# Rescheduling the attention-to-merge hand-over and the tail of the expert-retrieval phase, with a reworked index sum

A Trainium2 kernel in raw Bass, reviewed for correctness before it was run.

## The reference

~~~python
import jax, jax.numpy as jnp
from jax import lax
import numpy as np
D_MODEL = 1024
BATCH = 1
SEQ = 1024
DEPTH = 1
ATT_HEADS = 8
ATT_HEAD_DIM = 64
ATT_WIDTH = ATT_HEADS * ATT_HEAD_DIM
Q_BLOCK = 128
FORGET_BIAS_CENTER = 2.0
GM_GROUPS = 4
GM_GROUP_DIM = 128
GM_WIDTH = GM_GROUPS * GM_GROUP_DIM
GM_CHUNK = 128
PEER_HEADS = 8
PEER_KEY_DIM = 256
PEER_HALF = PEER_KEY_DIM // 2
N_KEYS = 128
N_EXPERTS = N_KEYS * N_KEYS
PEER_TOPK = 16
PEER_TOK_BLOCK = 128
IN_COLS = 3 * ATT_WIDTH + ATT_HEADS + 2 * GM_WIDTH + 2 * D_MODEL
SPLIT_POINTS = (ATT_WIDTH, 2 * ATT_WIDTH, 3 * ATT_WIDTH, 3 * ATT_WIDTH + ATT_HEADS,
                3 * ATT_WIDTH + ATT_HEADS + 2 * GM_WIDTH,
                3 * ATT_WIDTH + ATT_HEADS + 2 * GM_WIDTH + D_MODEL)
EPS = 1e-6
kernel_name = "fox_gmlp_peer_adaln_hybrid"
def rmsnorm(x, g):
    xf = x.astype(jnp.float32)
    y = xf * lax.rsqrt(jnp.mean(xf * xf, axis=-1, keepdims=True) + EPS)
    return (y * g.astype(jnp.float32)).astype(x.dtype)
def layernorm(x, g):
    xf = x.astype(jnp.float32)
    mu = jnp.mean(xf, axis=-1, keepdims=True)
    var = jnp.mean(jnp.square(xf - mu), axis=-1, keepdims=True)
    return ((xf - mu) * lax.rsqrt(var + EPS) * g.astype(jnp.float32)).astype(x.dtype)
def modulate(h, shift, scale):
    return h * (1.0 + scale[:, None, :]) + shift[:, None, :]
def fox_attention(q, k, v, log_f):
    B, S, H, Dh = q.shape
    nb = S // Q_BLOCK
    cum = jnp.cumsum(log_f.astype(jnp.float32), axis=1)
    cum_k = jnp.transpose(cum, (0, 2, 1))
    k_pos = jnp.arange(S)
    q_blocks = q.reshape(B, nb, Q_BLOCK, H, Dh).transpose(1, 0, 2, 3, 4)
    cq_blocks = cum_k.reshape(B, H, nb, Q_BLOCK).transpose(2, 0, 1, 3)
    starts = jnp.arange(nb) * Q_BLOCK
    scale = ATT_HEAD_DIM ** -0.5
    def one_block(args):
        q_blk, cq_blk, start = args
        s = jnp.einsum('bqhd,bkhd->bhqk', q_blk, k).astype(jnp.float32) * scale
        s = s + cq_blk[..., :, None] - cum_k[..., None, :]
        q_pos = start + jnp.arange(Q_BLOCK)
        causal = q_pos[:, None] >= k_pos[None, :]
        s = jnp.where(causal[None, None], s, -jnp.inf)
        p = jax.nn.softmax(s, axis=-1).astype(v.dtype)
        return jnp.einsum('bhqk,bkhd->bqhd', p, v)
    out = lax.map(one_block, (q_blocks, cq_blocks, starts))
    return out.transpose(1, 0, 2, 3, 4).reshape(B, S, H * Dh)
def gmlp_spatial_gating(z, ln_g, w_s, b_s):
    B, S, _ = z.shape
    u, v = jnp.split(z, 2, axis=-1)
    v = layernorm(v, ln_g)
    nc = S // GM_CHUNK
    v = v.reshape(B, nc, GM_CHUNK, GM_GROUPS, GM_GROUP_DIM)
    tril = jnp.tril(jnp.ones((GM_CHUNK, GM_CHUNK), dtype=bool))
    w = jnp.where(tril[None], w_s, jnp.zeros_like(w_s))
    mixed = jnp.einsum('gts,bcsgd->bctgd', w, v) + b_s.T[None, None, :, :, None]
    return u * mixed.reshape(B, S, GM_WIDTH)
def peer(h, w_query, sub_keys, expert_u, expert_v):
    B, S, D = h.shape
    n = B * S
    hf = h.reshape(n, D)
    q = (hf @ w_query).reshape(n, PEER_HEADS, 2, PEER_HALF)
    scores = jnp.einsum('nhpd,hpkd->nhpk', q, sub_keys).astype(jnp.float32)
    s_top, i_top = lax.top_k(scores, PEER_TOPK)
    cand_s = (s_top[:, :, 0, :, None] + s_top[:, :, 1, None, :]).reshape(n, PEER_HEADS, PEER_TOPK * PEER_TOPK)
    cand_i = (i_top[:, :, 0, :, None] * N_KEYS + i_top[:, :, 1, None, :]).reshape(n, PEER_HEADS, PEER_TOPK * PEER_TOPK)
    best_s, best_pos = lax.top_k(cand_s, PEER_TOPK)
    idx = jnp.take_along_axis(cand_i, best_pos, axis=-1)
    gates = jax.nn.softmax(best_s, axis=-1).astype(h.dtype)
    nblk = n // PEER_TOK_BLOCK
    def one_block(args):
        h_blk, idx_blk, g_blk = args
        u = jnp.take(expert_u, idx_blk, axis=0)
        act = jax.nn.gelu(jnp.einsum('thkd,td->thk', u, h_blk))
        vv = jnp.take(expert_v, idx_blk, axis=0)
        return jnp.einsum('thk,thkd->td', g_blk * act, vv)
    out = lax.map(one_block, (hf.reshape(nblk, PEER_TOK_BLOCK, D),
                              idx.reshape(nblk, PEER_TOK_BLOCK, PEER_HEADS, PEER_TOPK),
                              gates.reshape(nblk, PEER_TOK_BLOCK, PEER_HEADS, PEER_TOPK)))
    return out.reshape(B, S, D)
def setup_inputs(seed: int = 0) -> dict:
    key = jax.random.key(seed)
    ks = jax.random.split(key, 20)
    nrm = jax.random.normal
    L, D = DEPTH, D_MODEL
    return {
        "x": nrm(ks[0], (BATCH, SEQ, D), jnp.float32),
        "c": nrm(ks[1], (BATCH, D), jnp.float32),
        "w_mod": nrm(ks[2], (L, D, 6 * D), jnp.float32) * (0.5 * D ** -0.5),
        "b_mod": nrm(ks[3], (L, 6 * D), jnp.float32) * 0.02,
        "norm1_g": 1.0 + 0.05 * nrm(ks[4], (L, D), jnp.float32),
        "w_in": nrm(ks[5], (L, D, IN_COLS), jnp.float32) * D ** -0.5,
        "b_forget": FORGET_BIAS_CENTER + 0.5 * nrm(ks[6], (L, ATT_HEADS), jnp.float32),
        "ln_v_g": 1.0 + 0.05 * nrm(ks[7], (L, GM_WIDTH), jnp.float32),
        "w_spatial": nrm(ks[8], (L, GM_GROUPS, GM_CHUNK, GM_CHUNK), jnp.float32) * GM_CHUNK ** -0.5,
        "b_spatial": 1.0 + 0.1 * nrm(ks[9], (L, GM_GROUPS, GM_CHUNK), jnp.float32),
        "w_branch_a": nrm(ks[10], (L, ATT_WIDTH, D), jnp.float32) * ATT_WIDTH ** -0.5,
        "w_branch_b": nrm(ks[11], (L, GM_WIDTH, D), jnp.float32) * GM_WIDTH ** -0.5,
        "w_out": nrm(ks[12], (L, D, D), jnp.float32) * D ** -0.5,
        "norm2_g": 1.0 + 0.05 * nrm(ks[13], (L, D), jnp.float32),
        "w_query": nrm(ks[14], (L, D, PEER_HEADS * PEER_KEY_DIM), jnp.float32) * D ** -0.5,
        "sub_keys": nrm(ks[15], (L, PEER_HEADS, 2, N_KEYS, PEER_HALF), jnp.float32) * PEER_HALF ** -0.5,
        "expert_u": nrm(ks[16], (L, N_EXPERTS, D), jnp.float32) * D ** -0.5,
        "expert_v": nrm(ks[17], (L, N_EXPERTS, D), jnp.float32) * PEER_HEADS ** -0.5,
        "final_g": 1.0 + 0.05 * nrm(ks[18], (D,), jnp.float32),
    }
def reference(x, c, w_mod, b_mod, norm1_g, w_in, b_forget, ln_v_g, w_spatial, b_spatial,
              w_branch_a, w_branch_b, w_out, norm2_g, w_query, sub_keys, expert_u, expert_v,
              final_g):
    B, S, D = x.shape
    for l in range(DEPTH):
        mod = jax.nn.silu(c) @ w_mod[l] + b_mod[l]
        sh1, sc1, g1, sh2, sc2, g2 = jnp.split(mod, 6, axis=-1)
        h = modulate(rmsnorm(x, norm1_g[l]), sh1, sc1)
        proj = h @ w_in[l]
        q, k, v, f_logit, z, gate_a, gate_b = jnp.split(proj, SPLIT_POINTS, axis=-1)
        log_f = jax.nn.log_sigmoid(f_logit + b_forget[l])
        y_a = fox_attention(q.reshape(B, S, ATT_HEADS, ATT_HEAD_DIM),
                            k.reshape(B, S, ATT_HEADS, ATT_HEAD_DIM),
                            v.reshape(B, S, ATT_HEADS, ATT_HEAD_DIM), log_f)
        y_b = gmlp_spatial_gating(jax.nn.gelu(z), ln_v_g[l], w_spatial[l], b_spatial[l])
        merged = (jax.nn.sigmoid(gate_a) * (y_a @ w_branch_a[l])
                  + jax.nn.sigmoid(gate_b) * (y_b @ w_branch_b[l]))
        x = x + g1[:, None, :] * (merged @ w_out[l])
        h2 = modulate(rmsnorm(x, norm2_g[l]), sh2, sc2)
        x = x + g2[:, None, :] * peer(h2, w_query[l], sub_keys[l], expert_u[l], expert_v[l])
    return rmsnorm(x, final_g)
_drawn_inputs = setup_inputs
def setup_inputs(seed=0):
    import zlib
    import numpy as np
    out = dict(_drawn_inputs(seed))
    spreads = {}
    factors = {'b_mod': 3.358,
     'norm1_g': 4.522,
     'b_forget': 2.716,
     'ln_v_g': 8.0,
     'b_spatial': 4.318,
     'norm2_g': 14.066}
    for name, (base, spread) in spreads.items():
        noise = np.random.default_rng([zlib.crc32(name.encode()), seed]).standard_normal(out[name].shape)
        drawn = base * np.exp(spread * noise) if base else spread * noise
        out[name] = __import__('jax').numpy.asarray(drawn.astype(out[name].dtype))
    for name, factor in factors.items():
        out[name] = (out[name] * factor).astype(out[name].dtype)
    return out
~~~

## The kernel before

This version passed the check below.

Parts that the change does not touch are left out, as marked.

~~~python
from contextlib import ExitStack
import concourse.bass as bass
from concourse import mybir
F32 = mybir.dt.float32
F32R = mybir.dt.float32r
BF16 = mybir.dt.bfloat16
F16 = mybir.dt.float16
U32 = mybir.dt.uint32
ALU = mybir.AluOpType
ACT = mybir.ActivationFunctionType
AX = mybir.AxisListType
P = 128
D = 1024
SEQ = 1024
KD = D // P
TT = SEQ // P
HALF = 512
NH, DH = 8, 64
AW = NH * DH
GG, GD = 4, 128
GW = GG * GD
PH, TOPK, NKEYS = 8, 16, 128
PHALF = 128
NEXP = NKEYS * NKEYS
EPS = 1e-6
CW = 256
COL_K, COL_V, COL_F = AW, 2 * AW, 3 * AW
COL_U = 3 * AW + NH
COL_GV = COL_U + GW
COL_GATE = COL_U + 2 * GW
GATHERED = 3
DENSE = SEQ - GATHERED * P
HD = DENSE // 2
NEG = -1e30
LOWEST = -3.0e38
KB = 1024
BASE = 20992
RETRIEVE = "retrieve"
KEEP = 16512
class Core:
    def __init__(self, nc, ctx):
# ... lines 42 to 44 left out
        self.psum = ctx.enter_context(nc.psum_tensor("psum", [P, 8, HALF], F32))
        self.bank = [self.psum[:, n, :] for n in range(8)]
    def sem(self, name, lasting=False):
        stack, sems = {False: (self.early, self.early_sems), RETRIEVE: (self.second, self.second_sems)}.get(lasting, (None, None))
        s = (stack or self.ctx).enter_context(self.nc.semaphore(name))
# ... lines 50 to 70 left out
    def dram(self, name, shape, dt=F32):
        return self.nc.dram_tensor(name, shape, dt, kind="Internal").ap()
# ... lines 73 to 159 left out
class Norm:
# ... lines 161 to 168 left out
    ACT_TILES, DVE_TILES = ((0, 1), (4, 5)), ((2, 3), (6, 7))
# ... lines 170 to 194 left out
class Begin:
    FIRST_KEYS = 4
# ... lines 197 to 220 left out
class Middle:
    U = 8
    NC = D // CW
# ... lines 224 to 331 left out
    def split_first_lo(self, dve):
        dve.wait_ge(self.first_split, 1)
        self.nc.vector.tensor_tensor(self.first.lo[:], self.raw[0][:, 4:8], self.first.hi[:].bitcast(F32),
                                     ALU.subtract).then_inc(self.first_split, 1)
    def open_gate(self, act, c, b):
        act.wait_ge(self.gate_in[b], (c + 1) * 16)
        self.nc.scalar.activation(self.gate[b][:], self.gate[b][:], ACT.Sigmoid).then_inc(self.gate_open, 1)
# ... lines 339 to 461 left out
    def merge_ops(self, n):
# ... lines 463 to 474 left out
        return [(n, m, len(ops), out, lhsT, rhs) for m, (lhsT, rhs) in enumerate(ops)]
    def merge(self, pe, ops):
        for n, m, end, out, lhsT, rhs in ops:
            if n == 0 and m == 0:
# ... lines 479 to 533 left out
def front(nc, core, t, x, c_in, small, b_forget, norm, ring, ring_g, w_in, w_mod_first, w_mod_rest, w_spatial, b_spatial,
          h, u_t, gv, v, yb_hi, yb_lo, y, middle, retrieve_ahead):
    staged = [core.at(f"pj_staged{k}", 160 + 2 * k, [P, HALF]) for k in range(4)]
    WM = 3
# ... lines 538 to 549 left out
    FIRST = 4
    wm_first = [core.at(f"gm_wm_first{s}", 80 + 4 * s, [P, D]) for s in range(FIRST)]
    NSMALL = 8 * KD + GG
    R_L = 8 * KD
# ... lines 554 to 566 left out
    ALONE = 2
# ... lines 568 to 573 left out
    GV, F, V, LAST = at_slot["gv"], at_slot["f"], at_slot["v"], len(slots) - 1
    BLOCKS = 4 * KD
# ... lines 576 to 578 left out
    BESIDE = 32
    QK, QK_USES, GATE_SLOTS = V + 1, 8, 2 * D // P
# ... lines 581 to 591 left out
    scored, logits, shifted, exped, scaled, turned_p, weight_raised, weight_lowered, weighed, folded = (
        core.sem(f"at_{n}") for n in ("scored", "logits", "shifted", "exped", "scaled", "turned", "weight_raised",
                                      "weight_lowered", "weighed", "folded"))
    middle.attended, middle.ATTENDED = weighed, NH * 10
    v_split, y_hi, y_lo = (core.sem(f"at_{n}") for n in ("v_split", "y_hi", "y_lo"))
    UNITS, PAIRS = NH * TT, NH * TT // 2
    AHEAD_GATES = 2
# ... lines 599 to 615 left out
    with nc.Block() as block:
        @block.sync
        def _(sp):
# ... lines 619 to 686 left out
            for j in range(4):
                sp.wait_ge(stored[j], 16 * (QK_USES - 2))
            load_head(0)
            sp.wait_ge(gates_ready, 1)
            load_head(1)
            sp.wait_ge(rows_ready, 1)
            sp.dma_start(t.gate_rows.rearrange("g (k p) -> k g p", p=P), rows8[:]).then_inc(gates_stored, 16)
            for j in range(4):
                sp.wait_ge(stored[j], 16 * QK_USES)
            for hd in range(NH):
                for n in (2 * hd + 2, 2 * hd + 3):
                    if n < GATE_SLOTS:
                        load_gate(n)
                if hd + 2 < NH:
                    load_head(hd + 2)
            sp.wait_ge(gates_stored, 16)
            sp.wait_ge(scored, (NH - 1) * TT)
            middle.load_merge(sp, 0)
            sp.wait_ge(scored, UNITS)
            for j in range(2):
                sp.wait_ge(stored[j], 16 * (QK_USES + GATE_SLOTS))
            middle.load_gates(sp, 0, 0)
            sp.wait_ge(logits, UNITS)
            middle.load_gates(sp, 0, 1)
            middle.load_merge(sp, 1)
            middle.sync(sp)
            retrieve_ahead(sp)
            middle.sync_end(sp)
        @block.vector
        def _(dve):
            for s in range(2):
                dve.sem_inc(ring.lo_done[s], 1)
                dve.sem_inc(ring_g.lo_done[s], 1)
            dve.wait_ge(consts, 3)
            nc.vector.tensor_copy(t.ident_bf[:], t.ident[:])
            dve.wait_ge(cols_in, 16)
            nc.vector.tensor_copy(t.lnv[:], t.cols[:, R_L:NSMALL])
            def mod_dot(src, row, col):
                return nc.vector.tensor_tensor_reduce(out=src, in0=src, in1=row[:], scale=1.0, scalar=0.0, op0=ALU.mult, op1=ALU.add,
                                                      accum_out=t.mod[:, col:col + 1])
            def affine_dots(k):
                dve.wait_ge(silu_done, 1)
                dve.wait_ge(pr_wm_in[k % 4], 16 * (1 + k // 4))
                for which in range(2):
# ... lines 731 to 817 left out
            def lower_qk(n, j):
                use = 4 * (n - QK) + j
                dve.wait_ge(qk_hi, use + 1)
                wait(dve, stored[2 + use % 2], 16 * (use // 2))
                nc.vector.tensor_tensor(staged_r[2 + use % 2][:], core.bank[(first[n] + j) % 4], staged_r[use % 2][:].bitcast(F32),
                                        ALU.subtract).then_inc(ring.evicted, 1)
# ... lines 824 to 886 left out
            def lower_v(hd):
                dve.wait_ge(v_split, 2 * hd + 1)
                nc.vector.tensor_tensor(v_halves[hd % 2][:, :, DH:2 * DH], v[:, hd], v_halves[hd % 2][:, :, 0:DH].bitcast(F32),
                                        ALU.subtract).then_inc(v_split, 1)
            def fold(m):
                hd, qt = m // 4, 2 * (pieces(m) - 1)
                dve.wait_ge(folded, 2 * m + 1)
                nc.vector.tensor_tensor(y_t[hd % 2 * DH:(hd % 2 + 1) * DH, hd // 2, qt * P:(qt + 2) * P],
                                        core.bank[6][0:DH, m % 2 * 2 * P:(m % 2 + 1) * 2 * P], rest[:], ALU.add).then_inc(folded, 1)
            def lower_y(n):
                cb, to = y_part(n)
                dve.wait_ge(y_hi, n + 1)
# ... lines 899 to 904 left out
            split_gate(1)
            for m in range(PAIRS):
                more = m + 1 < PAIRS
                if more:
                    shift(2 * m + 2)
                    shift(2 * m + 3)
                lower_weights(m, 0)
                if m == PAIRS - 1:
                    break
                scale(2 * m + 2)
                if m == PAIRS - 2:
                    lower_y(0)
                if m:
                    fold(m - 1)
                scale(2 * m + 3)
                if m % 4 == 0 and m // 4 + 1 < NH:
                    lower_v(m // 4 + 1)
                if m == PAIRS - 3:
                    middle.split_first_lo(dve)
                if m == PAIRS - 2:
                    lower_y(1)
                for r in range(1, pieces(m)):
                    lower_weights(m, r)
                    if r == 1 and m % 4 == 1 and (m + 3) // 2 < GATE_SLOTS:
                        split_gate((m + 3) // 2)
                if m % 4 == 3 and (m + 3) // 2 < GATE_SLOTS:
                    split_gate((m + 3) // 2)
            middle.weigh(dve, 0)
            middle.split_lo(dve, nc.vector, 0)
            fold(PAIRS - 2)
            lower_y(2)
            lower_y(3)
            fold(PAIRS - 1)
            middle.weigh(dve, 1)
            for n in range(4, 8):
                lower_y(n)
            middle.weigh(dve, 2)
            middle.weigh(dve, 3)
            middle.split_lo(dve, nc.vector, 1)
            middle.vector(dve)
        @block.tensor
        def _(pe):
            pe.sem_inc(ring.products, ring.FREE + 1)
            pe.sem_inc(ring_g.products, ring_g.FREE + 1)
            pe.wait_ge(consts, 3)
            def turn(n):
                k, half = norm_units[n]
                norm.scaled(pe, half)
                if n >= 3:
                    pe.wait_ge(norm.affine, n - 2)
                for tt in range(4):
                    last = nc.tensor.transpose(core.bank[4 + n % 3][:, tt * P:(tt + 1) * P],
                                               norm.xn[:, half * 4 + tt, k * P:(k + 1) * P], t.ident[:])
# ... lines 958 to 1011 left out
            def gate_ops(g):
                n, half = g // 2, g % 2
                ops = [(w[:, kb, :], hh[:, kb, half * HALF:(half + 1) * HALF])
                       for w, hh in passes(ring_g.halves[n % 2], h) for kb in range(KD)]
                return [(g, m, len(ops), lhsT, rhs) for m, (lhsT, rhs) in enumerate(ops)]
            def gate(pe, ops):
                for g, m, end, lhsT, rhs in ops:
                    if m == 0:
                        if g % 2 == 0:
# ... lines 1021 to 1066 left out
                for a in range(2):
                    kt = 2 * r + a
                    skip = P if last_one and a else 0
                    to, cols = slice(base + skip, base + 2 * P), slice(2 * a * P, 2 * (a + 1) * P - skip)
                    nc.tensor.matmul(core.bank[6][:, to], v_halves[s][:, kt, :], weight_hi[c % 2][:, cols],
                                     start=r == 0 and a == 0, stop=False, skip_group_check=True)
                    last = nc.tensor.matmul(core.bank[6][0:DH, to], v_halves[s][:, kt, 0:DH], weight_lo[c % 2][:, cols],
                                            start=False, stop=last_one and a == 1, skip_group_check=True)
                last.then_inc(weighed, 1)
            pe.wait_ge(gates_ready, 1)
            pe.wait_ge(read, len(units))
            for g, columns in enumerate((t.mod[:, 2 * KD:3 * KD], t.mod[:, 5 * KD:6 * KD], t.a2[:], t.b2[:])):
                last = nc.tensor.transpose(core.bank[4][0:KD, g * P:(g + 1) * P], columns, t.ident[:])
            last.then_inc(gates_turned, 1)
            gate(pe, gate_ops(0))
            score(0)
            score(1)
            gate(pe, gate_ops(1))
            FILL = {4: (3, 3, 3, 3, 3, 3, 3, 3), 3: (4, 4, 4, 4, 4, 4), 2: (6, 6, 6, 6), 1: (10, 14)}
            due = None
            for m in range(PAIRS):
                if m + 1 < PAIRS:
                    score(2 * m + 2)
                    score(2 * m + 3)
                if m + AHEAD_GATES < 2 * GATE_SLOTS:
                    fill, ops = gate, gate_ops(m + AHEAD_GATES)
                else:
                    k = 2 * (m + AHEAD_GATES - 2 * GATE_SLOTS)
                    fill, ops = middle.merge, middle.merge_ops(k) + middle.merge_ops(k + 1)
                    pe.wait_ge(logits, UNITS - 2 if k == 0 else UNITS)
                at = 0
                for r in range(pieces(m)):
                    turn_weights(m, r)
                    n = FILL[pieces(m)][2 * r]
                    fill(pe, ops[at:at + n])
                    if due:
                        weigh(*due)
                    if m == PAIRS - 1:
                        weigh(m, r)
                    at += n
                    n = FILL[pieces(m)][2 * r + 1]
                    fill(pe, ops[at:at + n])
                    at += n
                    due = (m, r)
            pe.wait_ge(y_hi, 4)
            pe.wait_ge(y_lo, 4)
            middle.merge(pe, middle.merge_ops(4))
            pe.wait_ge(y_hi, 8)
            pe.wait_ge(y_lo, 8)
            middle.tensor(pe)
        @block.scalar
        def _(act):
            for s in range(2):
                act.sem_inc(ring.hi_done[s], 1)
            act.sem_inc(ring.evicted, 4)
            for s in range(2):
                act.sem_inc(ring_g.hi_done[s], 1)
            act.sem_inc(ring_g.evicted, 1)
# ... lines 1125 to 1162 left out
            for n, (kind, col, c, per) in enumerate(slots):
# ... lines 1164 to 1168 left out
                for j in range(per):
# ... lines 1170 to 1191 left out
                    else:
                        use = 4 * c + j
                        wait(act, stored[use % 2], 16 * (use // 2))
                        if use >= 2:
                            act.wait_ge(ring.evicted, at - 1 + ring.FREE)
# ... lines 1197 to 1209 left out
            def evict_gate(r):
                act.wait_ge(ring_g.products, ring_g.produced(r))
                act.wait_ge(stored[r % 2], 16 * (QK_USES + r // 2))
                if r < 2:
                    act.wait_ge(ring.evicted, first[LAST + 1] + ring.FREE)
# ... lines 1215 to 1226 left out
            def raise_v(hd):
                if hd == 0:
                    act.wait_ge(ring.lo_done[LAST % 2], LAST // 2 + 2)
                elif hd == 1:
                    act.wait_ge(v_split, 2)
                    for j in (2, 3):
                        act.wait_ge(stored[j], 16 * QK_USES)
                else:
                    act.wait_ge(weighed, first_piece(4 * hd - 4))
                nc.scalar.activation(v_halves[hd % 2][:, :, 0:DH], v[:, hd], ACT.Copy).then_inc(v_split, 1)
            def copy_rest(m):
                act.wait_ge(weighed, first_piece(m + 1))
                wait(act, folded, 2 * m)
                nc.scalar.activation(rest[:], core.bank[6][DH:2 * DH, m % 2 * 2 * P:(m % 2 + 1) * 2 * P], ACT.Copy).then_inc(folded, 1)
            def raise_y(n):
                cb, to = y_part(n)
                act.wait_ge(folded, 16 * cb + (12 if n == 3 else 16))
# ... lines 1244 to 1252 left out
            for m in range(PAIRS):
                if m + 1 < 2 * GATE_SLOTS:
                    evict_gate(m + 1)
                raise_weights(m, 0)
                if m == PAIRS - 1:
                    break
                exp(2 * m + 2)
                if m == PAIRS - 2:
                    raise_y(0)
                    raise_y(1)
                if m:
                    copy_rest(m - 1)
                exp(2 * m + 3)
                if m % 4 == 0 and m // 4 + 1 < NH:
                    raise_v(m // 4 + 1)
                if m == PAIRS - 3:
                    middle.split_first_hi(act, weighed, first_piece(PAIRS - 4))
                if m == PAIRS - 2:
                    middle.open_gate(act, 0, 0)
                for r in range(1, pieces(m)):
                    raise_weights(m, r)
                    if r == 1 and m % 4 == 1 and (m + 3) // 2 < GATE_SLOTS:
                        split_gate((m + 3) // 2)
                if m % 4 == 3 and (m + 3) // 2 < GATE_SLOTS:
                    split_gate((m + 3) // 2)
            middle.split_hi(act, 0)
            raise_y(2)
            raise_y(3)
            copy_rest(PAIRS - 2)
            raise_y(4)
            copy_rest(PAIRS - 1)
            for n in range(5, 8):
                raise_y(n)
            middle.open_gate(act, 0, 1)
            middle.split_hi(act, 1)
            middle.scalar(act)
        @block.gpsimd
        def _(pool):
            nc.gpsimd.memset(t.ident[:], 0.0).then_inc(idsem, 1)
            nc.gpsimd.memset(t.mask[:], 0.0).then_inc(idsem, 1)
            nc.gpsimd.memset(t.tri[:], 1.0).then_inc(idsem, 1)
            nc.gpsimd.iota(t.iota16[:], pattern=[[1, TOPK]], base=0, channel_multiplier=0,
                           allow_small_or_imprecise_dtypes=True)
            pool.wait_ge(idsem, 3)
            nc.gpsimd.affine_select(out=t.ident[:], in_=t.ident[:], compare_op=ALU.not_equal, fill=1.0, base=0,
                                    pattern=[[-1, P]], channel_multiplier=1).then_inc(consts, 1)
            nc.gpsimd.affine_select(out=t.mask[:], in_=t.mask[:], compare_op=ALU.is_ge, fill=NEG, base=0,
                                    pattern=[[-1, P]], channel_multiplier=1).then_inc(consts, 1)
            nc.gpsimd.affine_select(out=t.tri[:], in_=t.tri[:], compare_op=ALU.is_ge, fill=0.0, base=0,
                                    pattern=[[1, P]], channel_multiplier=-1).then_inc(consts, 1)
            pool.wait_ge(cols_in, 16)
            nc.gpsimd.tensor_scalar(t.scale1[:], t.b_mod[:, KD:2 * KD], 1.0, None, ALU.add)
            pool.drain()
            for k in range(KD):
# ... lines 1307 to 1310 left out
                pool.drain().then_inc(a_ready, 1)
            for use in range(2 * QK_USES):
                c, j = use // 4, use % 4
                rows_at = slice(c * CW + (j % 2) * P, c * CW + (j % 2 + 1) * P)
                pool.wait_ge(qk_hi, use + 1)
                pool.dma_start(t.qk_dram[0, rows_at, (j // 2) * HALF:(j // 2 + 1) * HALF], staged_r[use % 2][:].bitcast(F32)).then_inc(stored[use % 2], 16)
                pool.wait_ge(ring.evicted, first[QK + c] + j + 1 + ring.FREE)
                pool.dma_start(t.qk_dram[1, rows_at, (j // 2) * HALF:(j // 2 + 1) * HALF],
                               staged_r[2 + use % 2][:].bitcast(F32)).then_inc(stored[2 + use % 2], 16)
            for r in range(2 * GATE_SLOTS):
                pool.wait_ge(ring_g.evicted, r + 1 + ring_g.FREE)
                pool.dma_start(t.gate_dram[(r // 2) * P:(r // 2 + 1) * P, (r % 2) * HALF:(r % 2 + 1) * HALF],
                               staged[r % 2][:]).then_inc(stored[r % 2], 16)
            middle.gpsimd(pool)
class Ahead:
    FIRST, IN_HEADS, IN_TAIL = 2, 6, 7
    HEADS = IN_HEADS + IN_TAIL
    EVERY = NKEYS // 8
    EXTRA = 9
    BLOCKS = EVERY + EXTRA
    def __init__(self, nc, core, t, expert_u, expert_u_t, h):
# ... lines 1332 to 1334 left out
        self.dram = core.dram("ahead_dram", [self.BLOCKS, P, 2, HD])
        self.un_in, self.stored = core.sems("ah_un_in", 2, True), core.sems("ah_stored", 2, True)
        self.turned, self.hi_out, self.left, self.lo_out, self.hidden, self.gelued = (
            core.sem(f"ah_{n}", True) for n in ("turned", "hi_out", "left", "lo_out", "hidden", "gelued"))
# ... lines 1339 to 1359 left out
    TAIL_PLACES = (0, 2, 3, 4, 1, 5, 6)
# ... lines 1361 to 1366 left out
    TAIL_LOADS = (1, 2, 3, 0, 4, 5, 6)
# ... lines 1368 to 1400 left out
    def store(self, sp, n, half):
        sp.wait_ge(self.gelued, n * 2 + (half + 3))
        sp.dma_start(self.dram[bass.ds(n, 1), :, half, :].rearrange("a e t -> e (a t)"), self.g[half][:]).then_inc(self.stored[half], 16)
    def turn(self, pe, n, m):
        pe.wait_ge(*self.rows_in(n - self.HEADS))
# ... lines 1406 to 1436 left out
    def lower(self, act, n, m):
        for q in range(2):
            act.wait_ge(self.left, (n - self.HEADS) * 2 + (q + 1))
            self.nc.scalar.activation(self.ut(self.ut_lo, m, q), self.turn_bank[q].rearrange("p (k n) -> p k n", k=4),
                                      ACT.Copy).then_inc(self.lo_out, 1)
    def gelu(self, act, n, half, first=False):
        act.wait_ge(self.hidden, n * 2 + (half + 5))
        if not first:
            act.wait_ge(self.stored[half], n * 16)
        self.nc.scalar.activation(self.g[half][:], self.hide_bank[half][:, 0:HD], ACT.Gelu_apprx_tanh).then_inc(self.gelued, 1)
    def hide_last(self, pe):
# ... lines 1448 to 1450 left out
    def gelu_last(self, act):
        act.wait_ge(self.hidden, self.HEADS * 2 + 4)
        act.wait_ge(self.stored[1], (self.HEADS - 1) * 16)
        _, _, bank, g = self.last
        self.nc.scalar.activation(g[:], bank[:, 0:HD], ACT.Gelu_apprx_tanh).then_inc(self.gelued, 1)
# ... lines 1456 to 1461 left out
def retrieve(block, nc, core, t, ring, begin, w_query, h, pick_i, pick_j, gate, ahead):
# ... lines 1463 to 1466 left out
    NSUM, ROUND = TOPK + 7 * 8 + 8, 1.5 * 2.0 ** 23
# ... lines 1468 to 1482 left out
    HB = P // 2
# ... lines 1484 to 1488 left out
    U = 4
    JOBS, FIRST_JOB = ahead.IN_HEADS, ahead.FIRST
# ... lines 1491 to 1524 left out
    def _(pool):
        pool.sem_inc(ring.lo_done[1], 1)
        ring.split_lo(nc.gpsimd, pool, 1, 0, U)
        def decode(h, s):
# ... lines 1529 to 1560 left out
            for p in range(2):
                hot4 = hot[p].rearrange("p (t k) a -> p t k a", t=TT)
                pool.wait_ge(hot_done, h * 2 + (p + 1))
                nc.gpsimd.tensor_tensor(hot4, hot4, top_f[s][:, :, p, :].unsqueeze(2).to_broadcast([P, TT, TOPK, TOPK]),
# ... lines 1565 to 1619 left out
    def _(act):
# ... lines 1621 to 1629 left out
        def apart_squared(h, p):
            act.wait_ge(apart, h * 2 + (p + 1))
            nc.scalar.activation(hot[p], hot[p], ACT.Square)
            act.drain()
        def one_hot_side(h, p):
            nc.scalar.activation(hot[p], hot[p], ACT.Relu, scale=-1.0, bias=1.0).then_inc(hot_done, 1)
        def one_hot(h):
            for p in range(2):
# ... lines 1638 to 1651 left out
        def chunk(d, exps=None):
# ... lines 1653 to 1668 left out
            queries(d, 2)
            if d == PH - 1:
                ahead.gelu(act, n, 0)
            queries(d, 3)
            score(d, 1)
            if job:
                for half in range(1 if d == PH - 1 else 0, 2):
                    ahead.gelu(act, n, half, first=n == 0)
        chunk(0)
        nc.scalar.activation(t.minus[:], t.ident[:], ACT.Copy, scale=-1.0)
        chunk(1)
        for h in range(PH - 2):
            exponentials(h)
            chunk(h + 2, h)
        ahead.raise_columns(act, JOBS + 3)
        ahead.gelu(act, JOBS, 0)
        exponentials(PH - 2)
        ahead.gelu(act, JOBS, 1)
        apart_squared(PH - 2, 0)
        ahead.gelu(act, JOBS + 1, 0)
        one_hot_side(PH - 2, 0)
        apart_squared(PH - 2, 1)
        ahead.gelu(act, JOBS + 1, 1)
        one_hot_side(PH - 2, 1)
        ahead.gelu(act, JOBS + 2, 0)
        ahead.raise_columns(act, JOBS + 4)
        ahead.raise_columns(act, JOBS + 5)
        ahead.gelu(act, JOBS + 2, 1)
        ahead.raise_columns(act, JOBS + 6)
        ahead.gelu(act, JOBS + 3, 0)
        ahead.gelu(act, JOBS + 3, 1)
        ahead.gelu(act, JOBS + 4, 0)
        exponentials(PH - 1)
        ahead.gelu(act, JOBS + 4, 1)
        ahead.gelu(act, JOBS + 5, 0)
        ahead.gelu(act, JOBS + 5, 1)
        ahead.gelu(act, JOBS + 6, 0)
    @block.vector
    def _(dve):
        def top16(values, rest, top, top_i, then=None):
            for r in range(len(values)):
                nc.vector.max(top[r][:, 0:8], values[r])
            dve.drain()
            for r in range(len(values)):
                nc.vector.max_index(top_i[r][:, 0:8], top[r][:, 0:8], values[r])
                ins = nc.vector.match_replace(rest[r], top[r][:, 0:8], values[r], LOWEST)
# ... lines 1715 to 1757 left out
            nc.vector.tensor_scalar(last_less[:], last_place[:], float(TOPK), 8.0, ALU.is_lt, ALU.mult)
            dve.drain()
            nc.vector.tensor_scalar(last_eighth[:], last_eighth[:], -1.0, 0.0, ALU.add, ALU.max)
            nc.vector.tensor_tensor(last_less[:], last_less[:], last_place[:], ALU.add)
            dve.drain()
            nc.vector.scalar_tensor_tensor(out=a, in0=last_place[:], scalar=-64.0, in1=last_eighth[:], op0=ALU.add, op1=ALU.max)
            dve.drain()
            nc.vector.scalar_tensor_tensor(out=last_less[:], in0=a, scalar=-8.0, in1=last_less[:], op0=ALU.mult, op1=ALU.add)
            dve.drain()
            nc.vector.tensor_scalar(b, last_less[:], -8.0, 0.0, ALU.add, ALU.max)
            dve.drain()
        def conclude(h):
            at = slice(h * TOPK, (h + 1) * TOPK)
            dve.wait_ge(picked, h * 2 + 2)
            nc.vector.tensor_tensor(hots[:, :, 0:8], hots[:, :, 0:8], hots[:, :, 8:16], ALU.add)
            dve.drain()
            nc.vector.tensor_tensor(hots[:, :, 0:4], hots[:, :, 0:4], hots[:, :, 4:8], ALU.add)
            dve.drain()
            for p, pick in enumerate((pick_i, pick_j)):
                nc.vector.tensor_reduce(pick[:, :, at], hot[p].rearrange("p (t k) a -> p t k a", t=TT)[:, :, :, 0:4], AX.X, ALU.add)
            dve.drain().then_inc(concluded, 1)
        def pick_last():
            for p in range(2):
                nc.vector.tensor_tensor(last_hot[:, p], last_ab[:, p].unsqueeze(2).to_broadcast([P, HB, TOPK, 2]),
                                        last_iota[:].unsqueeze(1).to_broadcast([P, HB, TOPK, 2]), ALU.is_equal)
            dve.drain()
            for p in range(2):
                hot5 = last_hot[:, p].rearrange("p (t k) a b -> p t k (a b)", t=TT)
                nc.vector.tensor_tensor(hot5, hot5, last_top[:, :, p].rearrange("p t a b -> p t (a b)").unsqueeze(2).to_broadcast(
                    [P, TT, TOPK // 2, 2 * TOPK]), ALU.mult)
            dve.drain()
        def conclude_last(h):
            at = slice(h * TOPK, (h + 1) * TOPK)
            rows = last_hot[:].rearrange("p q k a b -> p (q k) a b")
            nc.vector.tensor_tensor(rows[:, :, 0:8, :], rows[:, :, 0:8, :], rows[:, :, 8:16, :], ALU.add)
            dve.drain()
            nc.vector.tensor_tensor(rows[:, :, 0:4, :], rows[:, :, 0:4, :], rows[:, :, 4:8, :], ALU.add)
            dve.drain()
            nc.vector.tensor_tensor(rows[:, :, 0:2, :], rows[:, :, 0:2, :], rows[:, :, 2:4, :], ALU.add)
            dve.drain()
            for p, pick in enumerate((pick_i, pick_j)):
                first, second = (last_hot[:, p, :, a, :].rearrange("p (t k) b -> p t k b", t=TT) for a in range(2))
                nc.vector.tensor_tensor(pick[:, :, at].rearrange("p t (k b) -> p t k b", b=2), first, second, ALU.add)
        def normalise():
            dve.wait_ge(exped, PH)
# ... lines 1803 to 1807 left out
        LAST = PH - 1
# ... lines 1809 to 1822 left out
class Scatter:
    G = 16
    def __init__(self, nc, core, t, ahead):
        self.nc, self.core, self.t, self.ahead = nc, core, t, ahead
        G, B = self.G, t.WB
# ... lines 1828 to 1839 left out
        self.copied, self.hot_dve, self.evicted = (core.sem(f"sc_{n}") for n in ("copied", "hot_dve", "evicted"))
        self.stored, self.first_stored = core.sems("sc_stored", 2), core.sem("sc_first_stored")
        self.rows_stored = core.sem("sc_rows_stored")
        self.turned, self.rounded, self.laid, self.based = (
            core.sem(f"sc_{n}") for n in ("turned", "rounded", "laid", "based"))
        self.FIRST_STEPS, self.ROW_STEPS = 4, (TT - GATHERED) * D // (2 * B)
    GATE_SCALE = 2.0 ** 15
    def prepare(self, block, pick_i, pick_j, gate, g_row, g_gate, settled):
# ... lines 1848 to 1872 left out
        def _(act):
# ... lines 1874 to 1880 left out
            ahead.gelu_last(act)
            ahead.gelu(act, self.job(0)[0], 0)
            for g in range(GATHERED):
                nc.scalar.activation(g_gate[:, :, g], gate[:, TT - GATHERED + g, :], ACT.Copy)
# ... lines 1885 to 1891 left out
    def job(self, k):
        return self.ahead.HEADS + k, k % 2
    def pairs(self, v, g):
        return v[:, g * self.G:(g + 1) * self.G].rearrange("p (a b) -> p a b", b=2).unsqueeze(2).to_broadcast(
            [P, self.G // 2, NKEYS, 2])
    def vector(self, dve, then):
        nc = self.nc
        keys = self.iota[:].unsqueeze(1).to_broadcast([P, self.G // 2, NKEYS, 2])
        for g in range(self.GROUPS):
# ... lines 1901 to 1903 left out
            else:
                dve.wait_ge(self.laid, 1)
            nc.vector.tensor_tensor(self.hot_j[s][:], keys, self.pairs(self.jt, g), ALU.is_equal)
            if g == 0:
                dve.wait_ge(self.laid, 2)
            nc.vector.tensor_tensor(self.hot_i[s][:], keys, self.pairs(self.it, g), ALU.is_equal)
            if g == 0:
                dve.wait_ge(self.rounded, 1)
# ... lines 1912 to 1914 left out
            nc.vector.tensor_tensor(self.hot_g[0][s][:], self.hot_j[s][:], self.pairs(self.gp[0], g), ALU.mult)
            nc.vector.tensor_tensor(self.hot_g[1][s][:], self.hot_j[s][:], self.pairs(self.gp[1], g), ALU.mult).then_inc(self.hot_dve, 1)
            then(g)
    def tensor(self, pe, then):
# ... lines 1919 to 1941 left out
    def scalar(self, act, then, between):
        ahead = self.ahead
        for g in range(self.GROUPS):
            tile = g // self.NG
            s = tile % 2
            if g % self.NG == 0 and tile >= 2:
                act.wait_ge(self.stored[s], tile // 2 * 16)
            for q in range(self.G // 4):
                act.wait_ge(self.copied, 4 * g + q + 1)
# ... lines 1951 to 1968 left out
    def stored_first(self, eng):
        eng.wait_ge(self.stored[0], (self.TILES + 1) // 2 * 16)
        eng.wait_ge(self.stored[1], (self.TILES // 2 - 1) * 16)
        eng.wait_ge(self.first_stored, 16)
    def sync(self, sp, then):
# ... lines 1974 to 1988 left out
    def stored_all(self, eng):
        for s in range(2):
            eng.wait_ge(self.stored[s], self.TILES // 2 * 16)
        eng.wait_ge(self.rows_stored, 16)
def experts(block, nc, core, t, expert_u, expert_u_t, expert_v, h, h_rows, acc, g_row, g_gate, ahead, scatter, end):
    PRIME = 24
    NSTEP = NKEYS // 2
    NB = DENSE // t.WB
    NKEPT = 4
    KEPT = NKEPT // 2
    NU = DENSE // P - KEPT
    PERIOD = 4
    PER = 4 * PERIOD - 2
    ROWS = 2 * GATHERED
    SLOTS = 2 * ROWS
# ... lines 2004 to 2012 left out
    LAST = 3
    pre = [core.at(f"ex_pre{k}", kb, [P, HD]) for k, kb in enumerate((-1.375, 94))]
    first_out = [[core.at(f"ex_first{j}{n}", kb + 1.25 * n, [P, HD]) for n in range(4)] for j, kb in enumerate((180, 172))]
    FIRST_TURN = scatter.GROUPS - scatter.NG
    FIRST_PARTS = ((1, 2), (3, 4), (5, 6, 7), (8, 9), (10, 11), (12, 13), (14, 15, 16), (17, 18), (19, 20), (21, 22), (23, 24, 25), (26, 27))
    PEELED = len(FIRST_PARTS) // PERIOD
# ... lines 2019 to 2033 left out
    LATE = NSTEP // PERIOD - 1 - ahead.EXTRA
    LATE_BEFORE = {2: 8, 3: 12, 4: 14, 5: 18, 6: 20}
# ... lines 2036 to 2063 left out
    ORDER = (("share", 0), ("kept", 0), ("share", 1), ("kept", 1), ("share", 2))
# ... lines 2065 to 2089 left out
    NI = NSTEP // PERIOD - 1
    ALL_HIDDEN = NI * PER - 2 * ahead.EXTRA + PER + PRIME
# ... lines 2092 to 2096 left out
    def _(sp):
# ... lines 2098 to 2115 left out
        for half in range(2):
            sp.wait_ge(ahead.stored[half], ahead.BLOCKS * 16)
        scatter.stored_all(sp)
        def step(i, j):
# ... lines 2120 to 2165 left out
    def _(pe):
# ... lines 2167 to 2231 left out
        LATEST = {0: ("hide", 2, -1), 1: ("share", -1, 1), 2: ("share", -1, 2), 3: ("share", -1, 2)}
# ... lines 2233 to 2243 left out
    def _(act):
# ... lines 2245 to 2274 left out
        def upper_block(i, j, e, last=False):
# ... lines 2276 to 2280 left out
            nc.scalar.activation(c_hi_at[LAST if last else c_set(j)][e][:], act_block[:], ACT.Copy).then_inc(c_hi, 2)
        def gelu(i, j, banks):
            for n in range(4):
                if n < units(j):
# ... lines 2285 to 2338 left out
        for half in range(2):
            act.wait_ge(ahead.stored[half], ahead.BLOCKS * 16)
        first_gelu(1, 0)
        for n in (2, 3):
# ... lines 2343 to 2375 left out
    def _(dve):
# ... lines 2377 to 2506 left out
        dve.wait_ge(scatter.first_stored, 16)
        dve.wait_ge(scatter.stored[1], scatter.TILES // 2 * 16)
        for e in range(2):
            weigh_block(0, 2, e)
# ... lines 2511 to 2558 left out
class Finish:
    ORDER = (5, 6, 7, 2, 3, 0, 4, 1)
    LATER = (2, 3, 4)
    ADDED = (5, 6, 2, 7, 3, 0, 4, 1)
# ... lines 2563 to 2581 left out
    def sync(self, sp, values_loaded):
# ... lines 2583 to 2585 left out
        for k, c in enumerate(self.ORDER):
            parts = (slice(0, HALF), slice(HALF, D)) if k == TT - 1 else (slice(0, D),)
            for n, cols in enumerate(parts):
                sp.wait_ge(self.normed, k + n + 1)
                sp.dma_start(self.out[0, c * P:(c + 1) * P, cols], self.weighed(c)[:, cols]).then_inc(self.stored, 16)
        sp.wait_ge(self.stored, (TT + 1) * 16)
    def gpsimd(self, pool):
        pieces = [(c, slice(HALF, D), self.x_later[n]) for n, c in enumerate(self.LATER)]
# ... lines 2594 to 2677 left out
def decoder_layer(nc, x, c, w_mod_first, w_mod_rest, small, w_in, b_forget, w_spatial, b_spatial, w_branch_a, w_branch_b,
          w_out, w_query, sub_keys_t, expert_u, expert_v, final_g, expert_u_t, out):
    with ExitStack() as ctx:
# ... lines 2681 to 2710 left out
        def retrieve_ahead(sp):
            sp.wait_ge(middle.out_products, len(middle.order))
            begin.load_keys(sp, 0)
            ring_q.load(sp, 1, 0, [(0, w_query[0, :, CW:2 * CW])], ahead=True)
# ... lines 2715 to 2733 left out
_INS = ["x", "c", "w_in", "b_forget", "w_spatial", "b_spatial", "w_branch_a", "w_branch_b", "w_out", "w_query", "expert_u", "expert_v", "final_g"]
def kernel(**inputs):
# ... lines 2736 to 2740 left out
    for name in _INS:
        a = np.ascontiguousarray(inputs[name])
        arrays[f"in_{name}"] = a
        args[name] = nc.dram_tensor(f"in_{name}", a.shape, mybir.dt.from_np(a.dtype), kind="ExternalInput").ap()
    columns = np.asarray(inputs["expert_u"])[0].reshape(NKEYS // 2, 2, NKEYS, KD, P).transpose(0, 4, 1, 3, 2)
    arrays["in_expert_u_t"] = np.ascontiguousarray(columns).reshape(NKEYS // 2, P, 2, D)
    args["expert_u_t"] = nc.dram_tensor("in_expert_u_t", (NKEYS // 2, P, 2, D), F32, kind="ExternalInput").ap()
# ... lines 2748 to 2750 left out
    for name, a in (("sub_keys_t", keys), ("w_mod_first", turned[0:2].transpose(1, 2, 0, 3)), ("w_mod_rest", turned[2:6].reshape(4 * KD, P, D)),
                    ("small", small.reshape(-1, P).T)):
        arrays[f"in_{name}"] = np.ascontiguousarray(a)
        args[name] = nc.dram_tensor(f"in_{name}", a.shape, F32, kind="ExternalInput").ap()
    out = nc.dram_tensor("out_dram", (1, SEQ, D), F32, kind="ExternalOutput").ap()
# ... lines 2756 to 2759 left out
~~~

## The change

The change shortens the hand-over from attention to the gated merge. The first gate chunk is loaded once its own blocks are in DRAM. The y halves needed first are raised and lowered inside the last loop trips, and eight merge matmuls are placed between the last two `weigh` calls so the tensor engine has work while bank 6 is drained. In the retrieval tail, Gelu evictions move ahead of the one-hot steps so the hidden banks free sooner. `conclude` replaces its four-wide `tensor_reduce` with one more halving add and a two-operand add.

~~~diff
--- before.py
+++ after.py
@@ -703,13 +703,15 @@
             sp.wait_ge(scored, (NH - 1) * TT)
             middle.load_merge(sp, 0)
             sp.wait_ge(scored, UNITS)
             for j in range(2):
-                sp.wait_ge(stored[j], 16 * (QK_USES + GATE_SLOTS))
+                sp.wait_ge(stored[j], 16 * (QK_USES + GATE_SLOTS // 2 + 2))
             middle.load_gates(sp, 0, 0)
             sp.wait_ge(logits, UNITS)
             middle.load_gates(sp, 0, 1)
             middle.load_merge(sp, 1)
+            for j in range(2):
+                sp.wait_ge(stored[j], 16 * (QK_USES + GATE_SLOTS))
             middle.sync(sp)
             retrieve_ahead(sp)
             middle.sync_end(sp)
         @block.vector
@@ -928,16 +930,18 @@
                     if r == 1 and m % 4 == 1 and (m + 3) // 2 < GATE_SLOTS:
                         split_gate((m + 3) // 2)
                 if m % 4 == 3 and (m + 3) // 2 < GATE_SLOTS:
                     split_gate((m + 3) // 2)
+                if m == PAIRS - 2:
+                    lower_y(2)
+                    lower_y(3)
             middle.weigh(dve, 0)
+            fold(PAIRS - 2)
             middle.split_lo(dve, nc.vector, 0)
-            fold(PAIRS - 2)
-            lower_y(2)
-            lower_y(3)
+            lower_y(4)
             fold(PAIRS - 1)
             middle.weigh(dve, 1)
-            for n in range(4, 8):
+            for n in range(5, 8):
                 lower_y(n)
             middle.weigh(dve, 2)
             middle.weigh(dve, 3)
             middle.split_lo(dve, nc.vector, 1)
@@ -1081,9 +1085,9 @@
             gate(pe, gate_ops(0))
             score(0)
             score(1)
             gate(pe, gate_ops(1))
-            FILL = {4: (3, 3, 3, 3, 3, 3, 3, 3), 3: (4, 4, 4, 4, 4, 4), 2: (6, 6, 6, 6), 1: (10, 14)}
+            FILL = {4: (3, 3, 3, 3, 3, 3, 3, 3), 3: (4, 4, 4, 4, 4, 4), 2: (6, 6, 6, 6), 1: (6, 10)}
             due = None
             for m in range(PAIRS):
                 if m + 1 < PAIRS:
                     score(2 * m + 2)
@@ -1100,11 +1104,13 @@
                     n = FILL[pieces(m)][2 * r]
                     fill(pe, ops[at:at + n])
                     if due:
                         weigh(*due)
+                    at += n
                     if m == PAIRS - 1:
+                        fill(pe, ops[at:at + 8])
                         weigh(m, r)
-                    at += n
+                        at += 8
                     n = FILL[pieces(m)][2 * r + 1]
                     fill(pe, ops[at:at + n])
                     at += n
                     due = (m, r)
@@ -1267,19 +1273,20 @@
                     raise_v(m // 4 + 1)
                 if m == PAIRS - 3:
                     middle.split_first_hi(act, weighed, first_piece(PAIRS - 4))
                 if m == PAIRS - 2:
-                    middle.open_gate(act, 0, 0)
+                    raise_y(2)
                 for r in range(1, pieces(m)):
                     raise_weights(m, r)
                     if r == 1 and m % 4 == 1 and (m + 3) // 2 < GATE_SLOTS:
                         split_gate((m + 3) // 2)
                 if m % 4 == 3 and (m + 3) // 2 < GATE_SLOTS:
                     split_gate((m + 3) // 2)
+                if m == PAIRS - 2:
+                    raise_y(3)
+                    middle.open_gate(act, 0, 0)
+            copy_rest(PAIRS - 2)
             middle.split_hi(act, 0)
-            raise_y(2)
-            raise_y(3)
-            copy_rest(PAIRS - 2)
             raise_y(4)
             copy_rest(PAIRS - 1)
             for n in range(5, 8):
                 raise_y(n)
@@ -1683,18 +1690,18 @@
         ahead.raise_columns(act, JOBS + 3)
         ahead.gelu(act, JOBS, 0)
         exponentials(PH - 2)
         ahead.gelu(act, JOBS, 1)
+        ahead.gelu(act, JOBS + 1, 0)
         apart_squared(PH - 2, 0)
-        ahead.gelu(act, JOBS + 1, 0)
+        ahead.gelu(act, JOBS + 1, 1)
         one_hot_side(PH - 2, 0)
         apart_squared(PH - 2, 1)
-        ahead.gelu(act, JOBS + 1, 1)
+        ahead.gelu(act, JOBS + 2, 0)
         one_hot_side(PH - 2, 1)
-        ahead.gelu(act, JOBS + 2, 0)
         ahead.raise_columns(act, JOBS + 4)
+        ahead.gelu(act, JOBS + 2, 1)
         ahead.raise_columns(act, JOBS + 5)
-        ahead.gelu(act, JOBS + 2, 1)
         ahead.raise_columns(act, JOBS + 6)
         ahead.gelu(act, JOBS + 3, 0)
         ahead.gelu(act, JOBS + 3, 1)
         ahead.gelu(act, JOBS + 4, 0)
@@ -1772,10 +1779,13 @@
             nc.vector.tensor_tensor(hots[:, :, 0:8], hots[:, :, 0:8], hots[:, :, 8:16], ALU.add)
             dve.drain()
             nc.vector.tensor_tensor(hots[:, :, 0:4], hots[:, :, 0:4], hots[:, :, 4:8], ALU.add)
             dve.drain()
+            nc.vector.tensor_tensor(hots[:, :, 0:2], hots[:, :, 0:2], hots[:, :, 2:4], ALU.add)
+            dve.drain()
             for p, pick in enumerate((pick_i, pick_j)):
-                nc.vector.tensor_reduce(pick[:, :, at], hot[p].rearrange("p (t k) a -> p t k a", t=TT)[:, :, :, 0:4], AX.X, ALU.add)
+                pairs = hot[p].rearrange("p (t k) a -> p t k a", t=TT)
+                nc.vector.tensor_tensor(pick[:, :, at], pairs[:, :, :, 0], pairs[:, :, :, 1], ALU.add)
             dve.drain().then_inc(concluded, 1)
         def pick_last():
             for p in range(2):
                 nc.vector.tensor_tensor(last_hot[:, p], last_ab[:, p].unsqueeze(2).to_broadcast([P, HB, TOPK, 2]),
~~~

## The check

The check is the build for the chip, then a run in the instruction-level simulator with its race detector on. The run must end, and the outputs must be finite and agree with the reference within bounds. The ways it can end:

A. it passes
B. a data race: two accesses to the same memory (SBUF, PSUM or DRAM) that nothing orders, a PSUM bank conflict among them
C. a semaphore race: a wait that different increments can meet, or an increment or clear that is not ordered with a wait and can change what the wait sees
D. deadlock or hang: instructions wait on each other for ever, whether the build finds the cycle, the simulator stops, or the run times out
E. NaN or inf turns up in an output or on the way
F. wrong values: finite, but they differ from the reference by more than the check allows
G. a read of memory that was never written or still holds another tile's data, or an access out of bounds
H. the build refuses the kernel: no space, an operand or instruction that the hardware rules do not allow, or a check of the builder such as low-precision accumulation
I. the chip stops the program with an error

## The review, before the run

**Gate store against gate load.** Each `stored[j]` (j = 0, 1) receives 8 q/k completions and then 16 gate completions. The new wait, `16 * (QK_USES + GATE_SLOTS // 2 + 2)`, is 16·18, so blocks r//2 = 0..9 are in `gate_dram`. Chunk 0 is CW = 256 columns, two blocks per branch: 0, 1 and 8, 9 if the two gates lie one after the other. The count fits exactly.

Store r+2 cannot be in flight with store r on one semaphore. `evict_gate` waits `stored[r % 2]` for `16 * (QK_USES + r // 2)` before refilling the buffer, so no later increment can meet this wait. Later rows are still being written, but they are disjoint. `load_head(0)` already reads `qk_dram` behind a similar partial wait.

**What the old full wait also covered.** It ordered the last reads of `staged[0]` and `staged[1]` (160–164 KB) before `load_gates` and `load_merge(sp, 1)`, and through `gate_in` before later ACT and DVE writes. Now only `middle.sync`, `retrieve_ahead` and `middle.sync_end` follow it. If `gate`, `raw[1]`, a split target or a `middle.weigh` target overlaps those 4 KB, there is a race. The addresses are not shown. The waits on `scored` and `logits` suggest these loads reuse head and logit-side buffers. `v_halves[1]`, which appears to reuse `staged[2:4]`, has its own `stored` wait. This place deserves the least trust.

**y parts.** The order of `raise_y` and `lower_y` is still 0..7 on both engines. `raise_y(3)` needs `folded` at 48+12 = 60, which is pairs 0..29. `copy_rest(29)` precedes it on ACT, and `fold(29)` precedes `lower_y(2)` and `lower_y(3)` on DVE. `raise_y(2)` needs 48. Pair 30 has two pieces, so it writes other columns of `y_t` than part 3 reads. `raise_y(0)` was already placed at m = 30, so the y buffers are presumably free by then.

**Cycle at m = 30 and 31.**
- ACT runs `raise_weights(30,1)`, `raise_y(3)`, `open_gate(0,0)`, `raise_weights(31,0)`, `copy_rest(30)`.
- DVE runs `lower_weights(30,1)`, `lower_y(2)`, `lower_y(3)`, `lower_weights(31,0)`, `middle.weigh(dve, 0)`, `fold(30)`.
- PE runs `turn_weights(31,0)`, 6 fills, `weigh(30,1)`, 8 fills, `weigh(31,0)`.

Beyond the `folded` count that `raise_y(3)` already waits for, `copy_rest(30)` needs only `weigh(30,1)`. `middle.weigh(dve, 0)` needs merge unit 0, issued in full at m = 30, and `gate_in[0]`. Even if `weigh(31,0)` waits for `folded` at 62, everything before it is reachable. `fold(31)` follows `lower_y(4)`, whose `raise_y(4)` needs only `folded` at 16.

**Fill counts.** The change from 10+14 to 6+8+10 still sums to 24, two units of 12 if the merge takes three passes over four blocks. `at` advances once per slice, so no op is lost or repeated. Unit 3 now starts before `weigh(31,0)`. The `logits` wait at `UNITS` covers units 2 and 3 together, which indicates four separate banks and no wait on `middle.weigh(dve, 1)`.

**`folded` and `rest`.** `copy_rest` and `fold` still alternate through the waits 2m and 2m+1. Moving `split_hi(0)` and `split_lo(0)` later leaves their own order intact.

**Retrieval tail.** The Gelus keep their (n, half) order, so the `hidden`, `gelued` and `stored` counts match. The `raise_columns` order is 3, 4, 5, 6 as before. `gelu(JOBS + 2, 0)` now precedes the `hot_done` increment of side 1. That would lock only if the hidden product of that job, or the store that frees its buffer, sits behind the pick of head 6. JOBS+3 is raised before all of these, so JOBS+2 should be prepared, but the producing code is not shown.

**`conclude`.** 16→8→4→2 in place with a drain between steps, then columns 0 and 1 are added. Shapes are [P, TT, TOPK] on all sides and all operands start at one partition. One-hot sums have a single nonzero term, so they are exact. `concluded` is still raised once, after both picks.

Chances: A 71%, B 12%, C 2%, D 9%, E 1%, F 2%, G 1%, H 1%, I 1%.

Forecast: A

## The result

The version deadlocked.

~~~text
DeadlockException: Deadlock detected!
simulate(): machine quiescent with 13 timeline(s) still parked — deadlock:
  core 0 I-1121: parked on SemWait { wait: SyncWait { sync_type: semaphore, id: 226, ant_name: Some("at_weight_raised"), wait_mode: sem_ge_imm, wait_value: Some(11), wait_reg: None }, receive_overhead_ns: 7 }
  core 0 I-1123: parked on DeviceAcquire { device: Engine { engine: DVE, component: WAIT_STAGE }, role: OTHER, parts: DeviceParts { mask: 65535, mode: 0 } }
  core 0 I-1124: parked on DeviceAcquire { device: Engine { engine: DVE, component: WAIT_STAGE }, role: OTHER, parts: DeviceParts { mask: 65535, mode: 0 } }
  core 0 I-3983: parked on DeviceAcquire { device: Engine { engine: PE, component: WAIT_STAGE }, role: OTHER, parts: DeviceParts { mask: 65535, mode: 0 } }
  core 0 I-3983: parked on SemWait { wait: SyncWait { sync_type: semaphore, id: 124, ant_name: Some("gt_evicted"), wait_mode: sem_ge_imm, wait_value: Some(7), wait_reg: None }, receive_overhead_ns: 29 }
  core 0 I-3984: parked on DeviceAcquire { device: Engine { engine: PE, component: WAIT_STAGE }, role: OTHER, parts: DeviceParts { mask: 65535, mode: 0 } }
  core 0 I-3985: parked on DeviceAcquire { device: Engine { engine: PE, component: WAIT_STAGE }, role: OTHER, parts: DeviceParts { mask: 65535, mode: 0 } }
  core 0 I-3987: parked on DeviceAcquire { device: Engine { engine: PE, component: WAIT_STAGE }, role: OTHER, parts: DeviceParts { mask: 65535, mode: 0 } }
  core 0 I-399: parked on SemWait { wait: SyncWait { sync_type: semaphore, id: 119, ant_name: Some("gt_hi_done0"), wait_mode: sem_ge_imm, wait_value: Some(4), wait_reg: None }, receive_overhead_ns: 0 }
  core 0 I-7070: parked on SemWait { wait: SyncWait { sync_type: semaphore, id: 123, ant_name: Some("gt_products"), wait_mode: sem_ge_imm, wait_value: Some(8), wait_reg: None }, receive_overhead_ns: 4 }
  core 0 I-7910: parked on SemWait { wait: SyncWait { sync_type: semaphore, id: 124, ant_name: Some("gt_evicted"), wait_mode: sem_ge_imm, wait_value: Some(7), wait_reg: None }, receive_overhead_ns: 8 }
  Core 0: ACT waits for PE, PE waits for ACT.
  The program has branches, so an instruction said to be still to come may never run.
  Core 0: ACT is stuck at I-7070 (EventSemaphore, just before kernel.py:1221): gt_products (Sem123) is 7 and must be >= 8. PE I-4043 (Matmult, kernel.py:1027) would add 1, but comes 52 instructions after I-3983, where PE is stuck; 19 more instructions would add to it.
[cut]
~~~

## The repair

A later version passed the same check. Against the failing version:

~~~diff
--- before.py
+++ after.py
@@ -928,18 +928,20 @@
                 for r in range(1, pieces(m)):
                     lower_weights(m, r)
                     if r == 1 and m % 4 == 1 and (m + 3) // 2 < GATE_SLOTS:
                         split_gate((m + 3) // 2)
                 if m % 4 == 3 and (m + 3) // 2 < GATE_SLOTS:
                     split_gate((m + 3) // 2)
                 if m == PAIRS - 2:
                     lower_y(2)
                     lower_y(3)
+            for j in range(2):
+                dve.wait_ge(stored[j], 16 * (QK_USES + GATE_SLOTS))
             middle.weigh(dve, 0)
             fold(PAIRS - 2)
             middle.split_lo(dve, nc.vector, 0)
             lower_y(4)
             fold(PAIRS - 1)
             middle.weigh(dve, 1)
             for n in range(5, 8):
                 lower_y(n)
             middle.weigh(dve, 2)
@@ -1080,45 +1082,44 @@
             pe.wait_ge(gates_ready, 1)
             pe.wait_ge(read, len(units))
             for g, columns in enumerate((t.mod[:, 2 * KD:3 * KD], t.mod[:, 5 * KD:6 * KD], t.a2[:], t.b2[:])):
                 last = nc.tensor.transpose(core.bank[4][0:KD, g * P:(g + 1) * P], columns, t.ident[:])
             last.then_inc(gates_turned, 1)
             gate(pe, gate_ops(0))
             score(0)
             score(1)
             gate(pe, gate_ops(1))
-            FILL = {4: (3, 3, 3, 3, 3, 3, 3, 3), 3: (4, 4, 4, 4, 4, 4), 2: (6, 6, 6, 6), 1: (6, 10)}
+            FILL = {4: (3, 3, 3, 3, 3, 3, 3, 3), 3: (4, 4, 4, 4, 4, 4), 2: (6, 6, 6, 6), 1: (10, 14)}
             due = None
             for m in range(PAIRS):
                 if m + 1 < PAIRS:
                     score(2 * m + 2)
                     score(2 * m + 3)
                 if m + AHEAD_GATES < 2 * GATE_SLOTS:
                     fill, ops = gate, gate_ops(m + AHEAD_GATES)
                 else:
                     k = 2 * (m + AHEAD_GATES - 2 * GATE_SLOTS)
                     fill, ops = middle.merge, middle.merge_ops(k) + middle.merge_ops(k + 1)
                     pe.wait_ge(logits, UNITS - 2 if k == 0 else UNITS)
                 at = 0
                 for r in range(pieces(m)):
                     turn_weights(m, r)
-                    n = FILL[pieces(m)][2 * r]
+                    n = 6 if m == PAIRS - 1 else FILL[pieces(m)][2 * r]
                     fill(pe, ops[at:at + n])
+                    at += n
                     if due:
                         weigh(*due)
+                    n = 8 if m == PAIRS - 1 else FILL[pieces(m)][2 * r + 1]
+                    fill(pe, ops[at:at + n])
                     at += n
                     if m == PAIRS - 1:
-                        fill(pe, ops[at:at + 8])
                         weigh(m, r)
-                        at += 8
-                    n = FILL[pieces(m)][2 * r + 1]
-                    fill(pe, ops[at:at + n])
-                    at += n
+                        fill(pe, ops[at:])
                     due = (m, r)
             pe.wait_ge(y_hi, 4)
             pe.wait_ge(y_lo, 4)
             middle.merge(pe, middle.merge_ops(4))
             pe.wait_ge(y_hi, 8)
             pe.wait_ge(y_lo, 8)
             middle.tensor(pe)
         @block.scalar
         def _(act):
~~~

## Which parts matter

Each of these was run through the same check:

- only the part of the repair at lines 937 to 937 (from `middle.weigh(dve, 0)`) of the failing version: deadlocked, as before
- only the part of the repair at lines 1089 to 1089 (from `FILL = {4: (3, 3, 3, 3, 3, 3, 3, 3), 3: (4, 4, 4, 4, 4, 4), 2: (6, 6, `) of the failing version: failed with a data race ("RaceCondition: Single-core race (core 0) / WRITE(mg_part1_119) without proper synchronization with prior op READ(pj_staged1_139) that updates pj_stored1 to 384, but this WRITE only waited on pj_stored1 >= 368. The prior op is SDMA packets on SWDGE queue 0 (qPoolDynamic) engines 0,1,2,3,4,5,6,7,8,9,10,11,12,13,14,15 (#63 on engine 0). / Prior Instruction I-8018 :  PL DMACopy wait:S[gt_evicted]>=33 out=[dt.float32@gate_dram_set+1966592:[[1024, 128], [1, 512]]] in=[dt.float32@pj_staged1_139_set:[[512, 128], [1, 512]]] queue=qPoolDynamic mode=Copy oob_is_err")
- only the part of the repair at lines 1104 to 1115 (from `n = FILL[pieces(m)][2 * r]`) of the failing version: deadlocked, as before
- the repair without its part at lines 937 to 937 (from `middle.weigh(dve, 0)`) of the failing version: failed with a data race ("RaceCondition: Single-core race (core 0) / WRITE(mg_part1_119) without proper synchronization with prior op READ(pj_staged1_139) that updates pj_stored1 to 384, but this WRITE only waited on pj_stored1 >= 368. The prior op is SDMA packets on SWDGE queue 0 (qPoolDynamic) engines 0,1,2,3,4,5,6,7,8,9,10,11,12,13,14,15 (#63 on engine 0). / Prior Instruction I-8018 :  PL DMACopy wait:S[gt_evicted]>=33 out=[dt.float32@gate_dram_set+1966592:[[1024, 128], [1, 512]]] in=[dt.float32@pj_staged1_139_set:[[512, 128], [1, 512]]] queue=qPoolDynamic mode=Copy oob_is_err")
- the repair without its part at lines 1089 to 1089 (from `FILL = {4: (3, 3, 3, 3, 3, 3, 3, 3), 3: (4, 4, 4, 4, 4, 4), 2: (6, 6, `) of the failing version: deadlocked, as before
- the repair without its part at lines 1104 to 1115 (from `n = FILL[pieces(m)][2 * r]`) of the failing version: passed the check

## Why

**The fault.** `FILL` is indexed by `pieces(m)`, so its entry for 1 serves every one-piece trip, not only the last. The change set that entry to `1: (6, 10)`. The missing eight operations are issued only under `if m == PAIRS - 1:`, as `fill(pe, ops[at:at + 8])`. `fold` uses `qt = 2 * (pieces(m) - 1)` for the four pairs of each head, so each head has one pair of one piece. The numbers below put it at m % 4 == 3.

In trips 3, 7, …, 27 the fill is `gate`, with `gate_ops(m + AHEAD_GATES)`. Every old `FILL` row sums to 24, three passes over KD = 8 blocks. The new entry issues 16 and drops the remainder, including the last matmul, which carries the `gt_products` increment.

**The arithmetic.**
- `ring_g.FREE` is 1. The race report's store waits `gt_evicted` >= 33 and writes offset 1966592 = 1920·1024 + 512, which is r = 31, and the wait is `r + 1 + ring_g.FREE`.
- `gt_products` starts at `ring_g.FREE + 1` = 2. Gates 0 to 4 bring it to 7. Gate 5, filled in trip m = 3, adds nothing.
- The report says a further instruction would add 1 and "19 more" would follow, 20 in all. Gates 6 to 31 are 26; six of them (9, 13, 17, 21, 25, 29) are truncated as well, leaving 20.

**The cycle.** In PE code order, trip 3 truncates gate 5 and trip 4 begins gate 6. There PE waits for `gt_evicted` >= 7. With one initial increment, that takes the sixth eviction, `evict_gate(5)`. In ACT code order, `evict_gate(5)` is the first statement of trip 4, and it waits for `gt_products` >= 8. PE is already past gate 5, and its next increment comes from gate 6's last matmul, behind its own wait. So ACT waits for PE and PE for ACT. The wait for `at_weight_raised` >= 11 is a consequence: pairs 0 to 3 give 4 + 3 + 2 + 1 = 10, and the eleventh, `raise_weights(4, 0)`, follows `evict_gate(5)`.

**The repair.** Restoring `1: (10, 14)` removes the deadlock and cures it: every gate again gets its 24 operations and its increment. The runs decide this: without that line the repair still deadlocks; with that line alone the kernel gets past the deadlock.

That line alone then exposes a second fault of the same change, a data race. A write to `mg_part1` is unordered with the last store's read of `pj_staged1`. It needs `stored[1]` = 16·24 = 384, but only 368 is known. The change had lowered the SP wait before `middle.load_gates(sp, 0, 0)` to 16·18 and put the full wait after the loads. The value 368 equals the wait in `evict_gate(31)`, 16·(8 + 15), so it probably reaches the writer through ACT. The two `dve.wait_ge(stored[j], 16 * (QK_USES + GATE_SLOTS))` added before `middle.weigh(dve, 0)` order the write behind the store. The repair without them races.

The rewritten loop body in lines 1104 to 1115 is not needed: the repair without it passes. With `(10, 14)` and the extra eight kept, the last trip issues 10, 8 and the remaining 6. The rewrite only restores the 6/8/10 split there.

**Not settled.** The body of `gate` and the definition of `pieces` are left out, and the race message does not name the instruction that writes `mg_part1`. The other moves were not run apart, but they stand in the passing repair.

## On a chip

The hang would occur on a chip too: the increment for gate 5 is never issued, and the Trainium skill's "Debugging Trainium Hangs" names an unsatisfiable set of semaphore waits as a usual cause of hangs. The race behind it could also do harm once the hang is gone, since by the race report nothing orders the write to `mg_part1`, which shares bytes with `pj_staged1`, behind the DMA that reads those bytes into `gate_dram`; no chip run is shown.

## The review in hindsight

The step that failed is "The change from 10+14 to 6+8+10 still sums to 24", followed by "`at` advances once per slice, so no op is lost or repeated". It assumed that the `FILL` entry for one piece is used only in trip 31.

The visible code says otherwise. `FILL[pieces(m)]` is read in every trip, `fold` makes each head's pairs run through the piece counts 1 to 4, and the extra eight stand under `if m == PAIRS - 1:`. Trip 3 therefore issues 6 + 10 = 16 of 24 gate operations. Since `evict_gate` waits on `ring_g.products`, a dropped last operation is a lost increment.

The deadlock share of 9% was spent on the end of the loop and the retrieval tail, while the stall came at trip 4.

The place named as deserving the least trust was a real second fault. The review asked whether one of several merge buffers, a `middle.weigh` target among them, overlaps `staged[0]` or `staged[1]`; the partial runs report an overlap of that kind, `mg_part1` with `pj_staged1`. It showed only once the deadlock was gone. The addresses of the merge buffers are left out, so it could not be closed by reading.

## What to carry to other kernels

When a constant in a shared table is changed for one special trip, list every trip that indexes that entry and total the work issued in each. A slice that stops short raises no error; if the dropped operation carries the semaphore increment, the first symptom can be a wait elsewhere that never ends. When a completion wait is weakened or moved later, list every read and write it had ordered, in other engines as well: here one write needed its own wait, and the deadlock hid that race.
